# Vector engine's prologue loop: order of the modulation-column add, the low-part split of the activations and the modulated input tile

A Trainium2 kernel in raw Bass, reviewed for correctness before it was run.

## The reference

~~~python
import jax, jax.numpy as jnp
from jax import lax
import numpy as np
D_MODEL = 2048
BATCH = 1
SEQ = 1024
DEPTH = 1
POOL_WINDOWS = (2, 4, 8, 16)
POOL_GROUPS = 4
POOL_GROUP_DIM = D_MODEL // 8
POOL_WIDTH = POOL_GROUPS * POOL_GROUP_DIM
MAX_POOL_WINDOW = 16
HEAD_DIM = 64
N_Q_HEADS = D_MODEL // 128
N_KV_HEADS = 4
Q_PER_KV = N_Q_HEADS // N_KV_HEADS
ATTN_WIDTH = N_Q_HEADS * HEAD_DIM
KV_WIDTH = N_KV_HEADS * HEAD_DIM
WINDOW = 128
BLOCK = 128
N_BRANCHES = 2
DEEPNORM_ALPHA = (2 * DEPTH) ** 0.25
DEEPNORM_BETA = (8 * DEPTH) ** -0.25
LN_EPS = 1e-5
OFF_PGATE = POOL_WIDTH
OFF_Q = 2 * POOL_WIDTH
OFF_K = OFF_Q + ATTN_WIDTH
OFF_V = OFF_K + KV_WIDTH
OFF_AGATE = OFF_V + KV_WIDTH
OFF_MERGE = OFF_AGATE + ATTN_WIDTH
N_IN = OFF_MERGE + N_BRANCHES * D_MODEL
kernel_name = "hybrid_pool_swa_sink_gated_deepnorm"
def _layernorm(x, g, b):
    xf = x.astype(jnp.float32)
    mu = jnp.mean(xf, axis=-1, keepdims=True)
    var = jnp.mean(jnp.square(xf - mu), axis=-1, keepdims=True)
    return ((xf - mu) * lax.rsqrt(var + LN_EPS) * g + b).astype(x.dtype)
def _pool_mixer(p, w_grp, scale):
    B, S, _ = p.shape
    cs = jnp.cumsum(p.astype(jnp.float32), axis=1)
    cs = jnp.pad(cs, ((0, 0), (MAX_POOL_WINDOW, 0), (0, 0)))
    pos = jnp.arange(S)
    pooled = []
    for g, w in enumerate(POOL_WINDOWS):
        lo, hi = g * POOL_GROUP_DIM, (g + 1) * POOL_GROUP_DIM
        win_sum = cs[:, MAX_POOL_WINDOW:, lo:hi] - cs[:, MAX_POOL_WINDOW - w:MAX_POOL_WINDOW - w + S, lo:hi]
        count = jnp.minimum(pos + 1, w).astype(jnp.float32)[None, :, None]
        pooled.append(win_sum / count)
    pooled = jnp.concatenate(pooled, axis=-1).astype(p.dtype) - p
    pooled = pooled.reshape(B, S, POOL_GROUPS, POOL_GROUP_DIM)
    mixed = jnp.einsum('bsgc,gcd->bsgd', pooled, w_grp).reshape(B, S, POOL_WIDTH)
    return mixed * scale
def _sliding_window_attention(q, k, v, sinks):
    B, S, _ = q.shape
    nb = S // BLOCK
    qb = q.reshape(B, nb, BLOCK, N_KV_HEADS, Q_PER_KV, HEAD_DIM)
    kb = k.reshape(B, nb, BLOCK, N_KV_HEADS, HEAD_DIM)
    vb = v.reshape(B, nb, BLOCK, N_KV_HEADS, HEAD_DIM)
    def with_prev(t):
        prev = jnp.pad(t[:, :-1], ((0, 0), (1, 0), (0, 0), (0, 0), (0, 0)))
        return jnp.concatenate([prev, t], axis=2)
    kw, vw = with_prev(kb), with_prev(vb)
    scores = jnp.einsum('bnqhgd,bnkhd->bnhgqk', qb, kw).astype(jnp.float32) * (HEAD_DIM ** -0.5)
    qi = jnp.arange(BLOCK)[:, None]
    kj = jnp.arange(2 * BLOCK)[None, :]
    rel = BLOCK + qi - kj
    band = (rel >= 0) & (rel < WINDOW)
    key_pos = jnp.arange(nb)[:, None] * BLOCK - BLOCK + kj
    valid = band[None] & (key_pos >= 0)[:, None, :]
    scores = jnp.where(valid[None, :, None, None], scores, -jnp.inf)
    sink = sinks.astype(jnp.float32).reshape(N_KV_HEADS, Q_PER_KV)[None, None, :, :, None, None]
    m = jnp.maximum(jnp.max(scores, axis=-1, keepdims=True), sink)
    e = jnp.exp(scores - m)
    probs = (e / (jnp.sum(e, axis=-1, keepdims=True) + jnp.exp(sink - m))).astype(v.dtype)
    o = jnp.einsum('bnhgqk,bnkhd->bnqhgd', probs, vw)
    return o.reshape(B, S, ATTN_WIDTH)
def _layer(x, c, w_ada, b_ada, w_in, w_pool_grp, pool_scale, sinks, w_pool_up, w_attn_up, w_out, ln_g, ln_b):
    mod = jax.nn.silu(c) @ w_ada + b_ada
    shift, scale, gate = jnp.split(mod, 3, axis=-1)
    u = x * (1 + scale[:, None, :]) + shift[:, None, :]
    h = u @ w_in
    p_in, p_gate, q, k, v, a_gate, g_merge = jnp.split(
        h, [OFF_PGATE, OFF_Q, OFF_K, OFF_V, OFF_AGATE, OFF_MERGE], axis=-1)
    y_pool = _pool_mixer(p_in, w_pool_grp, pool_scale) * jax.nn.silu(p_gate)
    y_attn = _sliding_window_attention(q, k, v, sinks) * jax.nn.silu(a_gate)
    g_pool, g_attn = jnp.split(jax.nn.sigmoid(g_merge), N_BRANCHES, axis=-1)
    merged = g_pool * (y_pool @ w_pool_up) + g_attn * (y_attn @ w_attn_up)
    out = merged @ w_out
    return _layernorm(DEEPNORM_ALPHA * x + gate[:, None, :] * out, ln_g, ln_b)
def setup_inputs(seed: int = 0) -> dict:
    key = jax.random.key(seed)
    ks = jax.random.split(key, 14)
    D = D_MODEL
    f32 = jnp.float32
    nrm = lambda k, shape, s: jax.random.normal(k, shape, f32) * s
    col_scale = jnp.ones((N_IN,), f32).at[OFF_V:OFF_AGATE].set(DEEPNORM_BETA)
    return {
        "x": nrm(ks[0], (BATCH, SEQ, D), 1.0),
        "c": nrm(ks[1], (BATCH, D), 1.0),
        "w_ada": nrm(ks[2], (DEPTH, D, 3 * D), D ** -0.5),
        "b_ada": nrm(ks[3], (DEPTH, 3 * D), 0.02),
        "w_in": nrm(ks[4], (DEPTH, D, N_IN), D ** -0.5) * col_scale,
        "w_pool_grp": nrm(ks[5], (DEPTH, POOL_GROUPS, POOL_GROUP_DIM, POOL_GROUP_DIM), POOL_GROUP_DIM ** -0.5),
        "pool_scale": 1.0 + nrm(ks[6], (DEPTH, POOL_WIDTH), 0.1),
        "sinks": nrm(ks[7], (DEPTH, N_Q_HEADS), 1.0),
        "w_pool_up": nrm(ks[8], (DEPTH, POOL_WIDTH, D), POOL_WIDTH ** -0.5 * DEEPNORM_BETA),
        "w_attn_up": nrm(ks[9], (DEPTH, ATTN_WIDTH, D), ATTN_WIDTH ** -0.5 * DEEPNORM_BETA),
        "w_out": nrm(ks[10], (DEPTH, D, D), D ** -0.5 * DEEPNORM_BETA),
        "ln_g": 1.0 + nrm(ks[11], (DEPTH, D), 0.05),
        "ln_b": nrm(ks[12], (DEPTH, D), 0.02),
    }
def reference(x, c, w_ada, b_ada, w_in, w_pool_grp, pool_scale, sinks, w_pool_up, w_attn_up, w_out, ln_g, ln_b):
    for l in range(DEPTH):
        x = _layer(x, c, w_ada[l], b_ada[l], w_in[l], w_pool_grp[l], pool_scale[l], sinks[l],
                   w_pool_up[l], w_attn_up[l], w_out[l], ln_g[l], ln_b[l])
    return x
_drawn_inputs = setup_inputs
def setup_inputs(seed=0):
    import zlib
    import numpy as np
    out = dict(_drawn_inputs(seed))
    spreads = {}
    factors = {'b_ada': 8.0, 'pool_scale': 6.125, 'sinks': 8.0, 'ln_b': 2.909}
    for name, (base, spread) in spreads.items():
        noise = np.random.default_rng([zlib.crc32(name.encode()), seed]).standard_normal(out[name].shape)
        drawn = base * np.exp(spread * noise) if base else spread * noise
        out[name] = __import__('jax').numpy.asarray(drawn.astype(out[name].dtype))
    for name, factor in factors.items():
        out[name] = (out[name] * factor).astype(out[name].dtype)
    return out
~~~

## The kernel before

This version passed the check below.

Parts that the change does not touch are left out, as marked.

~~~python
from contextlib import ExitStack
import concourse.bass as bass
from concourse import mybir
F32 = mybir.dt.float32
F32R = mybir.dt.float32r
ALU = mybir.AluOpType
ACT = mybir.ActivationFunctionType
AX = mybir.AxisListType
P = 128
D = 2048
S = 1024
NK = D // P
POOL_WINDOWS = (2, 4, 8, 16)
PAD = 16
PW = 1024
AW = 1024
KVW = 256
HD = 64
BLK = 128
NB = S // BLK
QG = 4
OFF_PGATE = PW
OFF_Q = 2 * PW
OFF_K = OFF_Q + AW
OFF_V = OFF_K + KVW
OFF_AGATE = OFF_V + KVW
OFF_MERGE = OFF_AGATE + AW
ALPHA = 2.0 ** 0.25
EPS = 1e-5
MASKED = -1e30
GC = 256
HS = S // 2
NPAIR = 8
RING = 4
G_V, G_PIN, G_SILU, G_Q, G_MERGE, G_UP, G_OUT = 1, 2, 6, 14, 18, 34, 42
READ_UP = 4 * G_MERGE
OC = 512
NOUT = 8
LN_SLOT = (1, 2, 0, 1)
DIRECT = 4
REST_AT = 1
LAG = 2
PASSES = ((0, 0), (0, 1), (1, 0))
# ... lines 44 to 47 left out
def hybrid_layer(nc, x, c, w_ada, b_ada, w_in, w_pool_grp, pool_scale, sinks,
                 w_pool_up, w_attn_up, w_out, ln_g, ln_b, out):
    with ExitStack() as ctx:
        def sb(name, shape, dt=F32):
            return ctx.enter_context(nc.sbuf_tensor(name, shape, dt))
        def sem(name):
            return ctx.enter_context(nc.semaphore(name))
        def scratch(name, shape):
            return nc.dram_tensor(name, shape, F32, kind="Internal").ap()
# ... lines 57 to 65 left out
        with nc.sbuf_tensor("act_raw", [P, 2, NK, S], F32) as act_raw:
# ... lines 67 to 74 left out
        ctanh = sb("ctanh", [P, 16])
        bias_mod = sb("bias_mod", [P, NK, 2])
        bias_gate = sb("bias_gate", [P, NK])
        mod = sb("mod", [P, NK, 2])
        gcol = sb("gcol", [P, NK])
        pscale = sb("pscale", [P, 8])
# ... lines 81 to 87 left out
        with nc.sbuf_tensor("R2", [P, 5120], F32) as R2:
            pass
        with nc.sbuf_tensor("pooled", [P, 2, 2, S], F32R) as pooled, \
                nc.sbuf_tensor("wg", [P, 2, 2, 256], F32R) as wg:
            pass
        with nc.sbuf_tensor("qs", [P, 2, QG * BLK], F32R) as qs, \
                nc.sbuf_tensor("ks", [P, 2, 2 * BLK], F32R) as ks, \
                nc.sbuf_tensor("vz", [P, 2, 2, 2, P], F32R) as vz, \
                nc.sbuf_tensor("pt", [P, 2, 2, QG * BLK], F32R) as pt:
# ... lines 97 to 108 left out
        PB = PAD + S
# ... lines 110 to 128 left out
        ps = ctx.enter_context(nc.psum_tensor("ps", [P, 8, 512], F32))
# ... lines 130 to 145 left out
        acc_made = sem("acc_made")
        mod_done = sem("mod_done")
        mod_made = sem("mod_made")
        u_made = sem("u_made")
        a_hi = sem("a_hi")
# ... lines 151 to 222 left out
        IN, PUP, AUP, OUT = range(4)
# ... lines 224 to 231 left out
        def _(sp):
# ... lines 233 to 241 left out
            def load_ada(k):
                prev = before(ada_slot, k)
                for s, off in ((0, D), (1, 0)):
                    if prev is not None:
                        sp.wait_ge(mod_done, 2 * prev + s + 1)
                    sp.dma_start(ada_slots[ada_slot[k]][:, s], ada_v[:, :, off + k * P:off + (k + 1) * P]).then_inc(
                        ada_landed[ada_slot[k]][s], 16)
# ... lines 249 to 259 left out
            with sp.Fori(0, 4) as i:
                for j in range(NPAIR):
                    load_pair(i + G_PIN, j, IN, i * GC, 2 * j)
            sp.wait_ge(mod_done, 2 * NK)
            for part, off in ((0, OFF_PGATE), (1, OFF_AGATE)):
                with sp.Fori(0, 4) as i:
# ... lines 266 to 473 left out
        def _(pe):
# ... lines 475 to 527 left out
            for k in range(NK + LAG):
# ... lines 529 to 533 left out
                def mod_columns():
                    for s in range(2):
# ... lines 536 to 538 left out
                        nc.tensor.matmul(ps[:, 5, s:s + 1], acc[:, k % 2, s, :], ones[:], start=False, stop=True,
                                         skip_group_check=True).then_inc(mod_done, 1)
                def turn_rest():
                    pe.wait_ge(mod_made, k + 1)
                    turn_x(k, 1).then_inc(x_turned, 1)
                columns = []
# ... lines 545 to 703 left out
                            lambda a: act[:, a, k, 0:HS],
                            k == 0, k == NK - 1, done=gemm_done if k == NK - 1 else None)
        @block.scalar
        def _(act_e):
            def hi_pair(q0, i):
                s = i % RING
                act_e.wait_ge(w_landed[s], q0 * (16 // RING) + 16 * (i // RING + 1))
                wait(act_e, w_used, q0 + (i - RING + 1))
                nc.scalar.copy(wsp[:, s, 0].rearrange("p k n -> p (k n)"),
                               wraw[:, s].rearrange("p k n -> p (k n)")).then_inc(w_hi, 1)
            def group(g, hooks=None):
                for i in range(NPAIR):
                    hi_pair(first_pair(g), i + 3)
                    if hooks and i in hooks:
                        hooks[i]()
            def out_group(og, hooks=None, last=False):
                for i in range(NK):
                    if not last or i + 3 < NK:
                        hi_pair(first_out(og), i + 3)
                    if hooks and i in hooks:
                        hooks[i]()
            act_e.wait_ge(cols_t, 1)
            nc.scalar.activation(ctanh[:], ps[:, 7, 0:16], ACT.Tanh, scale=0.5).then_inc(c_tanh, 1)
            act_e.wait_ge(cols_c, 6)
            for k in range(NK + 1):
                def ada_products(s):
                    if k < NK:
                        act_e.wait_ge(ada_landed[ada_slot[k]][s], 16 * uses(ada_slot, k))
                        for t in range(DIRECT, 16):
                            w = ada_slots[ada_slot[k]][:, s, t, :]
                            ins = nc.scalar.activation(w, w, ACT.Identity, scale=csb[:, t:t + 1])
                        ins.then_inc(ada_mult, 1)
                for s in range(2):
                    ada_products(s)
                if k >= 1:
                    act_e.wait_ge(u_made, k)
                    nc.scalar.copy(act[:, 0, k - 1, :], u32).then_inc(a_hi, 1)
                if k % 2 == 1:
                    hi_pair(0, k - 1)
                    hi_pair(0, k)
            for i in range(3):
                hi_pair(0, 2 * NPAIR + i)
            group(G_V)
            with act_e.Fori(0, 4) as i:
                group(i + G_PIN)
            with act_e.Fori(0, 8) as i:
                def gate_mult(m):
                    def go():
                        act_e.wait_ge(agate_landed[m], i * 16 + 16)
                        for t in range(16):
                            ins = nc.scalar.activation(adag[:, m, t, :], adag[:, m, t, :], ACT.Identity,
                                                       scale=csb[:, t:t + 1])
                        ins.then_inc(gmult, 1)
                    return go
                group(i + G_SILU, {2: gate_mult(0), 5: gate_mult(1)})
                for b in range(4):
                    act_e.wait_ge(gemm_done, (i + G_SILU) * 4 + (1 + b))
                    act_e.wait_ge(dve_read, (i + G_SILU) * 4 + (b - 3))
                    nc.scalar.activation(tanhb[:, b], ps[:, b, :], ACT.Tanh, scale=0.5).then_inc(tanh_made, 1)
            with act_e.Fori(0, 4) as i:
                def split_wg():
                    act_e.wait_ge(wg_landed, i * 16 + 16)
                    nc.scalar.copy(wg[:, 0].rearrange("p c n -> p (c n)"),
                                   wgraw.rearrange("p c n -> p (c n)")).then_inc(wg_hi, 1)
                def split_pooled(kc):
                    def go():
                        act_e.wait_ge(win_made, 2 * i + (kc + 1))
                        nc.scalar.copy(pooled[:, 0, kc, :], win[1][:, PAD:]).then_inc(pooled_hi, 1)
                    return go
                group(i + G_Q, {0: split_wg, 2: split_pooled(0), 4: split_pooled(1)})
            def merge_group(n, p, it, extra={}):
                first = isinstance(n, int) and n == 0
                hfs = slice(1, 2) if first else slice(0, 2)
                keys = slice(BLK, 2 * BLK) if first else slice(0, 2 * BLK)
                def tidx(par, hf):
                    return 2 * it + par if first else 4 * it - 4 + (2 * par + hf)
                def split_qkv():
                    act_e.wait_ge(q_landed, it * 64 + 64)
                    if not first or it:
                        act_e.wait_ge(pv_done, 2 * it if first else 4 * it - 4)
                    nc.scalar.copy(qs[:, 0], qraw.rearrange("p g n -> p (g n)"))
                    nc.scalar.copy(ks[:, 0, keys], kraw[:, keys])
                    for par in range(2):
                        cs = slice(par * HD, (par + 1) * HD)
                        ins = nc.scalar.copy(vz[:, 0, par, hfs, cs], vraw[:, hfs, cs])
                    ins.then_inc(qkv_hi, 1)
                def exps(par):
                    act_e.wait_ge(neg_made, 2 * it + par + 1)
                    for g in range(QG):
                        nc.scalar.activation(prob[:, par, g, keys], prob[:, par, g, keys], ACT.Exp,
                                             bias=small[:, 4 * par + 1, g:g + 1],
                                             accum_out=small[:, 4 * par + 2, g:g + 1])
                    act_e.wait_ge(dsink_made, 2 * it + par + 1)
                    nc.scalar.activation(small[:, 4 * par + 3], small[:, 4 * par + 3], ACT.Exp).then_inc(exp_made, 1)
                def pt_split(par, hf):
                    if first and hf == 0:
                        return
                    act_e.wait_ge(turned, tidx(par, hf) + 1)
                    if first:
                        wait(act_e, pv_done, tidx(par, hf))
                    else:
                        wait(act_e, pv_done, tidx(par, hf) - 1)
                    nc.scalar.copy(pt[:, hf, 0], ps[:, 6, :]).then_inc(pt_hi, 1)
                def step(i):
                    return lambda: [f() for f in {
                        0: [split_qkv], 2: [lambda: exps(0)], 3: [lambda: exps(1)],
                        4: [lambda: pt_split(0, 0)], 5: [lambda: pt_split(0, 1)],
                        6: [lambda: pt_split(1, 0)], 7: [lambda: pt_split(1, 1)]}.get(i, []) + extra.get(i, [])]
                group(it + G_MERGE, {i: step(i) for i in range(NPAIR)})
                for b in range(4):
                    act_e.wait_ge(gemm_done, it * 4 + (4 * G_MERGE + 1 + b))
                    act_e.wait_ge(stored[b], it * 16 + 16 * G_MERGE)
                    nc.scalar.activation(stage[:, b], ps[:, b, :], ACT.Tanh, scale=0.5).then_inc(act_read, 1)
            act_e.wait_ge(vz_zeroed, 1)
            merge_group(0, 0, 0)
            merge_group(0, 1, 1)
            with act_e.Fori(1, NB - 1) as n:
                merge_group(n, 0, 2 * n)
                merge_group(n, 1, 2 * n + 1)
            def fill_hi(f, last_user):
                slot = fill_slot[f]
                act_e.wait_ge(fill_landed[slot], 16 * uses(fill_slot, f))
                act_e.wait_ge(w_used, first_pair(last_user) + (f % NK) // 2 + 1)
                nc.scalar.copy(act[:, 0, f % NK, :], fill_raw[slot]).then_inc(a_hi, 1)
            def y_fill(f):
                return lambda: fill_hi(f, G_UP - 1)
            def m_fill(f):
                return lambda: fill_hi(f, G_OUT - 1)
            merge_group(NB - 1, 0, 2 * NB - 2)
            merge_group(NB - 1, 1, 2 * NB - 1,
                        {i: [y_fill(NK + 2 * i - 8), y_fill(NK + 2 * i - 7)] for i in range(4, 8)})
            group(G_UP, {i: (lambda i=i: (y_fill(NK + 8 + 2 * i)(), y_fill(NK + 9 + 2 * i)())) for i in range(4)})
            with act_e.Fori(1, 7) as i:
                group(i + G_UP)
            group(G_OUT - 1, {i: (lambda i=i: (m_fill(2 * NK + 2 * i - 8)(), m_fill(2 * NK + 2 * i - 7)()))
                              for i in range(4, 8)})
            def square_root(n):
                act_e.wait_ge(var_made, n + 1)
                nc.scalar.activation(lnc[:, 1], lnc[:, 0], ACT.Sqrt).then_inc(std_made, 1)
            def late(k):
                def go():
                    act_e.wait_ge(late_landed[k % 2], 16 * (k // 2 + 1))
                    if k == 0:
                        act_e.wait_ge(w_used, first_out(4))
                    nc.scalar.copy(act[:, 0, k, 0:HS], lateraw[:, k % 2]).then_inc(late_hi, 1)
                return go
            out_group(0, {i: m_fill(2 * NK + 8 + i) for i in range(8)})
            for og in range(1, 4):
                out_group(og)
            out_group(4, {1: lambda: square_root(0)})
            out_group(5, {k: late(k) for k in range(NK)})
            out_group(6, last=True)
            for t in range(4):
                square_root(1 + t)
        @block.vector
        def _(dve):
            links = [0]
            def link(ins):
                links[0] += 1
                ins.then_inc(chain, 1)
                dve.wait_ge(chain, links[0])
            def lo_pair(q0, i):
                s = i % RING
                dve.wait_ge(w_hi, q0 + (i + 1))
                nc.vector.tensor_tensor(wsp[:, s, 1], wraw[:, s], wsp[:, s, 0].bitcast(F32),
                                        ALU.subtract).then_inc(w_lo, 1)
            def group(g, hooks=None):
                for i in range(NPAIR):
                    lo_pair(first_pair(g), i + 3)
                    if hooks and i in hooks:
                        hooks[i]()
            def out_group(og, hooks=None, last=False):
                for i in range(NK):
                    if not last or i + 3 < NK:
                        lo_pair(first_out(og), i + 3)
                    if hooks and i in hooks:
                        hooks[i]()
            nc.vector.memset(ones[:], 1.0).then_inc(ones_made, 1)
            dve.wait_ge(c_tanh, 1)
            nc.vector.scalar_tensor_tensor(csb[:], ctanh[:], 1.0, ps[:, 7, 0:16], ALU.add, ALU.mult).then_inc(cols_c, 1)
            dve.wait_ge(cols_c, 1)
            nc.vector.tensor_scalar(csb[:], csb[:], 0.5, None, ALU.mult).then_inc(cols_c, 1)
            nc.vector.tensor_scalar(bias_mod[:, :, 0], ps[:, 7, 80:96], 1.0, None, ALU.add).then_inc(cols_c, 1)
            nc.vector.tensor_copy(bias_mod[:, :, 1], ps[:, 7, 64:80]).then_inc(cols_c, 1)
            nc.vector.tensor_copy(bias_gate[:], ps[:, 7, 96:112]).then_inc(cols_c, 1)
            nc.vector.tensor_scalar(pscale[:], ps[:, 7, 128:136], 0.5, None, ALU.mult).then_inc(cols_c, 1)
            dve.wait_ge(cols_c, 6)
            dve.wait_ge(consts, 21)
            link(nc.vector.reciprocal(corr[:], corr[:]))
            for g, w in enumerate(POOL_WINDOWS):
                nc.vector.tensor_scalar(corr[:, g], corr[:, g], float(w), 1.0, ALU.mult, ALU.max)
            for k in range(NK + 1):
                def ada_sum(s):
                    if k < NK:
                        dve.wait_ge(ada_mult, 2 * k + s + 1)
                        nc.vector.tensor_reduce(acc[:, k % 2, s, :],
                                                ada_slots[ada_slot[k]][:, s, DIRECT:, :].rearrange("p t d -> p d t"),
                                                AX.X, ALU.add).then_inc(acc_made, 1)
                for s in range(2):
                    ada_sum(s)
                if k >= 1:
                    dve.wait_ge(a_hi, k)
                    nc.vector.tensor_tensor(act[:, 1, k - 1, :], u32, act[:, 0, k - 1, :].bitcast(F32),
                                            ALU.subtract).then_inc(a_lo, 1)
                if k < NK:
                    dve.wait_ge(mod_done, 2 * k + 2)
                    nc.vector.tensor_tensor(mod[:, k, :], ps[:, 5, 0:2], bias_mod[:, k, :], ALU.add).then_inc(mod_made, 1)
                    dve.wait_ge(mod_made, k + 1)
                    dve.wait_ge(x_turned, k + 1)
                    for h in range(2):
                        ins = nc.vector.tensor_scalar(u32[:, h * HS:(h + 1) * HS], ps[:, 4 + h, :], mod[:, k, 0:1],
                                                      mod[:, k, 1:2], ALU.mult, ALU.add)
                    ins.then_inc(u_made, 1)
                if k % 2 == 1:
                    lo_pair(0, k - 1)
                    lo_pair(0, k)
            for i in range(3):
                lo_pair(0, 2 * NPAIR + i)
            for b in range(4):
                dve.wait_ge(gemm_done, b + 1)
                nc.vector.tensor_copy(stage0[:, b], ps[:, b, :]).then_inc(dve_read, 1)
            for b in range(2):
                dve.wait_ge(gemm_done, 5 + b)
                nc.vector.tensor_copy(stage[:, b], ps[:, 6 + b, :]).then_inc(dve_read, 1)
            group(G_V)
            for b in range(2):
                dve.wait_ge(gemm_done, 7 + b)
                nc.vector.tensor_copy(stage[:, 2 + b], ps[:, 4 + b, :]).then_inc(dve_read, 1)
            def copy_banks(g):
                for b in range(4):
                    dve.wait_ge(gemm_done, g * 4 + (1 + b))
                    dve.wait_ge(stored[b], g * 16)
                    nc.vector.tensor_copy(stage[:, b], ps[:, b, :]).then_inc(dve_read, 1)
            with dve.Fori(0, 4) as i:
                group(i + G_PIN)
                copy_banks(i + G_PIN)
            with dve.Fori(0, 8) as i:
                def gate_sum(m):
                    dve.wait_ge(gmult, 2 * i + (m + 1))
                    nc.vector.tensor_reduce(acc[:, m, 0, :], adag[:, m].rearrange("p t d -> p d t"),
                                            AX.X, ALU.add).then_inc(acc_made, 1)
                def gate_col(m):
                    dve.wait_ge(gmod_done, 2 * i + (m + 1))
                    nc.vector.tensor_tensor(gcol[:, bass.ds(2 * i + m, 1)], ps[:, 6, m:m + 1],
                                            bias_gate[:, bass.ds(2 * i + m, 1)], ALU.add).then_inc(gcol_made, 1)
                group(i + G_SILU, {3: lambda: gate_sum(0), 6: lambda: (gate_col(0), gate_sum(1))})
                for b in range(4):
                    dve.wait_ge(tanh_made, i * 4 + (b + 1))
                    dve.wait_ge(stored[b], (i + G_SILU) * 16)
                    nc.vector.scalar_tensor_tensor(stage[:, b], tanhb[:, b], 1.0, ps[:, b, :], ALU.add, ALU.mult
                                                   ).then_inc(dve_read, 1)
                gate_col(1)
            dve.wait_ge(gcol_made, 16)
            nc.vector.tensor_scalar(gcol[:], gcol[:], 0.5, None, ALU.mult).then_inc(gcol_made, 1)
            nc.vector.memset(praw[:, :, 0:PAD], 0.0)
            dve.wait_ge(grow_t, 1)
            nc.vector.tensor_copy(rows[0:16, 0, :], ps[0:16, 7, 0:P]).then_inc(grow_c, 1)
            for g, w in enumerate(POOL_WINDOWS):
                def wg_split():
                    dve.wait_ge(wg_hi, g + 1)
                    nc.vector.tensor_tensor(wg[:, 1], wgraw, wg[:, 0].bitcast(F32), ALU.subtract).then_inc(wg_lo, 1)
                def pool_window(kc):
                    dve.wait_ge(p_landed, 16 * (g + 1))
                    wait(dve, pooled_lo, 2 * g + kc)
                    src, width, n = praw[:, kc], 1, g
                    while width < w:
                        dst = win[1] if n % 2 == 0 else win[0]
                        lo = 2 * width - 1
                        link(nc.vector.tensor_tensor(dst[:, lo:], src[:, lo:], src[:, lo - width:PB - width], ALU.add))
                        src, width, n = dst, 2 * width, n - 1
                    link(nc.vector.tensor_tensor(src[:, PAD:2 * PAD], src[:, PAD:2 * PAD], corr[:, g], ALU.mult))
                    nc.vector.scalar_tensor_tensor(win[1][:, PAD:], src[:, PAD:], 1.0 / w, praw[:, kc, PAD:],
                                                   ALU.mult, ALU.subtract).then_inc(win_made, 1)
                def pooled_split(kc):
                    dve.wait_ge(pooled_hi, 2 * g + kc + 1)
                    nc.vector.tensor_tensor(pooled[:, 1, kc], win[1][:, PAD:], pooled[:, 0, kc].bitcast(F32),
                                            ALU.subtract).then_inc(pooled_lo, 1)
                def mixed():
                    dve.wait_ge(ps_landed, 16 * (g + 1))
                    for b in range(4):
                        dve.wait_ge(mix_done, 4 * g + b + 1)
                        nc.vector.scalar_tensor_tensor(psilu[:, b], ps[:, 4 + b, :],
                                                       pscale[:, 2 * g + b // 2:2 * g + b // 2 + 1], psilu[:, b],
                                                       ALU.mult, ALU.mult).then_inc(mix_read, 1)
                group(g + G_Q, {0: lambda: (wg_split(), pool_window(0)),
                                2: lambda: (pooled_split(0), pool_window(1)),
                                4: lambda: pooled_split(1), 7: mixed})
                copy_banks(g + G_Q)
            nc.vector.memset(vz[:].bitcast(F32), 0.0).then_inc(vz_zeroed, 1)
            def merge_group(n, p, it, extra={}):
                first = isinstance(n, int) and n == 0
                hfs = slice(1, 2) if first else slice(0, 2)
                keys = slice(BLK, 2 * BLK) if first else slice(0, 2 * BLK)
                def tidx(par, hf):
                    return 2 * it + par if first else 4 * it - 4 + (2 * par + hf)
                def qkv_split():
                    dve.wait_ge(qkv_hi, it + 1)
                    nc.vector.tensor_tensor(qs[:, 1], qraw.rearrange("p g n -> p (g n)"), qs[:, 0].bitcast(F32),
                                            ALU.subtract)
                    nc.vector.tensor_tensor(ks[:, 1, keys], kraw[:, keys], ks[:, 0, keys].bitcast(F32), ALU.subtract)
                    for par in range(2):
                        cs = slice(par * HD, (par + 1) * HD)
                        ins = nc.vector.tensor_tensor(vz[:, 1, par, hfs, cs], vraw[:, hfs, cs],
                                                      vz[:, 0, par, hfs, cs].bitcast(F32), ALU.subtract)
                    ins.then_inc(qkv_lo, 1)
                def maxima(par):
                    dve.wait_ge(qk_done, 2 * it + par + 1)
                    dve.sem_inc(dve_steps, 1)
                    for g in range(QG):
                        off = (g % 2) * 2 * BLK
                        hd = (2 * p + par) * QG + g
                        ins = nc.vector.tensor_tensor_reduce(
                            out=prob[:, par, g, keys], in0=ps[:, 4 + g // 2, off + keys.start:off + keys.stop],
                            in1=mask[:, keys], scale=HD ** -0.5, scalar=sink[:, hd:hd + 1], op0=ALU.add,
                            op1=ALU.max, accum_out=small[:, 4 * par, g:g + 1])
                    ins.then_inc(max_made, 1)
                    dve.wait_ge(max_made, 2 * it + par + 1)
                    nc.vector.tensor_scalar(small[:, 4 * par + 1], small[:, 4 * par], -1.0, None, ALU.mult
                                            ).then_inc(neg_made, 1)
                    h0 = (2 * p + par) * QG
                    nc.vector.tensor_tensor(small[:, 4 * par + 3], sink[:, h0:h0 + QG], small[:, 4 * par],
                                            ALU.subtract).then_inc(dsink_made, 1)
                def normalise(par):
                    dve.wait_ge(exp_made, 2 * it + par + 1)
                    nc.vector.tensor_tensor(small[:, 4 * par + 2], small[:, 4 * par + 2], small[:, 4 * par + 3],
                                            ALU.add).then_inc(den_made, 1)
                    dve.wait_ge(den_made, 2 * it + par + 1)
                    nc.vector.reciprocal(small[:, 4 * par + 2], small[:, 4 * par + 2]).then_inc(rden_made, 1)
                    dve.wait_ge(rden_made, 2 * it + par + 1)
                    for g in range(QG):
                        ins = nc.vector.tensor_scalar(prob[:, par, g, keys], prob[:, par, g, keys],
                                                      small[:, 4 * par + 2, g:g + 1], None, ALU.mult)
                    ins.then_inc(prob_made, 1)
                def pt_split(par, hf):
                    if first and hf == 0:
                        return
                    dve.wait_ge(pt_hi, tidx(par, hf) + 1)
                    nc.vector.tensor_tensor(pt[:, hf, 1], ps[:, 6, :], pt[:, hf, 0].bitcast(F32), ALU.subtract
                                            ).then_inc(pt_lo, 1)
                def step(i):
                    return lambda: [f() for f in {
                        0: [qkv_split], 1: [lambda: maxima(0)], 3: [lambda: maxima(1), lambda: normalise(0)],
                        4: [lambda: pt_split(0, 0), lambda: normalise(1)], 5: [lambda: pt_split(0, 1)],
                        6: [lambda: pt_split(1, 0)], 7: [lambda: pt_split(1, 1)]}.get(i, []) + extra.get(i, [])]
                group(it + G_MERGE, {i: step(i) for i in range(NPAIR)})
                dve.wait_ge(pv_done, 2 * it + 2 if first else 4 * it)
                dve.wait_ge(asilu_landed, it * 32 + 32)
                wait(dve, yatt_stored, it * 32)
                nc.vector.scalar_tensor_tensor(yst.rearrange("p g n -> p (g n)"), ps[:, 7, :], 0.5,
                                               asilu.rearrange("p g n -> p (g n)"), ALU.mult, ALU.mult
                                               ).then_inc(yatt_made, 1)
            merge_group(0, 0, 0)
            merge_group(0, 1, 1)
            with dve.Fori(1, NB - 1) as n:
                merge_group(n, 0, 2 * n)
                merge_group(n, 1, 2 * n + 1)
            def fill_lo(f):
                def go():
                    dve.wait_ge(a_hi, f + 1)
                    nc.vector.tensor_tensor(act[:, 1, f % NK], fill_raw[fill_slot[f]],
                                            act[:, 0, f % NK].bitcast(F32), ALU.subtract).then_inc(a_lo, 1)
                return go
            def gated(i, which):
                dve.wait_ge(tg_landed[which], i * 16 + 16)
                for b in range(4):
                    t, h = b // 2, b % 2
                    cs = slice(h * HS, (h + 1) * HS)
                    dve.wait_ge(gemm_done, i * 8 + (READ_UP + 64 + 4 * which + b + 1))
                    nc.vector.scalar_tensor_tensor(tgate[which][:, t, cs], tgate[which][:, t, cs], 1.0,
                                                   ps[:, 4 * which + b, :], ALU.add, ALU.mult).then_inc(dve_read, 1)
            def up_group(i, hooks):
                inner = hooks.get(4)
                group(i + G_UP, hooks | {4: lambda: (gated(i, 0), inner and inner())})
                gated(i, 1)
                dve.wait_ge(dve_read, i * 8 + (READ_UP + 8))
                for b in range(4):
                    t, h = b // 2, b % 2
                    cs = slice(h * HS, (h + 1) * HS)
                    nc.vector.tensor_tensor(tgate[1][:, t, cs], tgate[1][:, t, cs], tgate[0][:, t, cs], ALU.add
                                            ).then_inc(m_made, 1)
            merge_group(NB - 1, 0, 2 * NB - 2)
            merge_group(NB - 1, 1, 2 * NB - 1,
                        {i: [fill_lo(NK + 2 * i - 8), fill_lo(NK + 2 * i - 7)] for i in range(4, 8)})
            up_group(0, {i: (lambda i=i: (fill_lo(NK + 8 + 2 * i)(), fill_lo(NK + 9 + 2 * i)())) for i in range(4)})
            with dve.Fori(1, 7) as i:
                up_group(i, {})
            up_group(7, {i: (lambda i=i: (fill_lo(2 * NK + 2 * i - 8)(), fill_lo(2 * NK + 2 * i - 7)()))
                         for i in range(4, 8)})
            def residual(og, tiles):
                h, c = og // 4, og % 4
                cols = slice(c * OC, (c + 1) * OC)
                bank = 4 * (og % 2)
                dve.wait_ge(x_in_z[c], 16 * (h + 1))
                for t in tiles:
                    dve.wait_ge(gemm_done, READ_UP + 128 + 4 * og + t + 1)
                    nc.vector.tensor_tensor(ps[:, bank + t, :], ps[:, bank + t, :], gateb[:, cols], ALU.mult
                                            ).then_inc(zg_made, 1)
                for t in tiles:
                    dve.wait_ge(zg_made, 4 * og + t + 1)
                    nc.vector.scalar_tensor_tensor(z[:, t, cols], z[:, t, cols], ALPHA, ps[:, bank + t, :],
                                                   ALU.mult, ALU.add).then_inc(dve_read, 1)
            def statistics(og, tiles):
                c = og % 4
                for t in tiles:
                    dve.wait_ge(dve_read, READ_UP + 64 + 4 * og + t + 1)
                    ins = nc.vector.bn_stats(stats[:, t, c, :], z[:, t, c * OC:(c + 1) * OC])
                link(ins)
            def norm_columns(n, tiles):
                for t in tiles:
                    ins = nc.vector.bn_aggr(mv[:, t], stats[:, t].rearrange("p a s -> p (a s)"))
                link(ins)
                nc.vector.tensor_scalar(lnc[:, 0], mv[:, :, 1], EPS, None, ALU.add).then_inc(var_made, 1)
                dve.wait_ge(std_made, n + 1)
                link(nc.vector.reciprocal(lnc[:, 2], lnc[:, 1]))
                link(nc.vector.tensor_tensor(lnc[:, 3], lnc[:, 2], lnc[:, 2], ALU.mult))
                link(nc.vector.tensor_tensor(lnc[:, 3], lnc[:, 3], lnc[:, 0], ALU.mult))
                link(nc.vector.tensor_scalar(lnc[:, 3], lnc[:, 3], -0.5, 1.5, ALU.mult, ALU.add))
                link(nc.vector.tensor_tensor(lnc[:, 4], lnc[:, 2], lnc[:, 3], ALU.mult))
            def scaled(t, cols, g):
                return nc.vector.scalar_tensor_tensor(z[:, t, cols], z[:, t, cols], mv[:, t, 0:1], g,
                                                      ALU.subtract, ALU.mult)
            def shifted(t, cols, b):
                nc.vector.scalar_tensor_tensor(z[:, t, cols], z[:, t, cols], lnc[:, 4, t:t + 1], b,
                                               ALU.mult, ALU.add).then_inc(zb_made, 1)
            def norm_scale(cc):
                def go():
# ... lines 1130 to 1172 left out
_INS = ["x", "c", "w_ada", "b_ada", "w_in", "w_pool_grp", "pool_scale", "sinks", "w_pool_up", "w_attn_up",
        "w_out", "ln_g", "ln_b"]
_OUT = ((1, S, D), "float32")
def kernel(**inputs):
# ... lines 1177 to 1182 left out
    for name in _INS:
        a = _np.ascontiguousarray(inputs[name])
        arrays[f"in_{name}_dram"] = a
        args.append(nc.dram_tensor(f"in_{name}_dram", a.shape, _mybir.dt.from_np(a.dtype), kind="ExternalInput").ap())
    args.append(nc.dram_tensor("out_0_dram", _OUT[0], _mybir.dt.from_np(_np.dtype(_OUT[1])), kind="ExternalOutput").ap())
# ... lines 1188 to 1191 left out
~~~

## The change

The prologue produces one 128-row slice of the modulated input per trip. PE forms the shift and scale columns, Vector adds their biases into `mod`, PE then transposes the rest of x into bank 5, and Vector writes `u32`, which is split into high and low parts. The change issues the `mod` add before the low split of the previous slice. PE's `turn_rest`, which waits on `mod_made`, can then start without waiting for Scalar's high copy and Vector's subtract, so the second transpose overlaps that subtract.

~~~diff
--- before.py
+++ after.py
@@ -900,15 +900,16 @@
                                                 ada_slots[ada_slot[k]][:, s, DIRECT:, :].rearrange("p t d -> p d t"),
                                                 AX.X, ALU.add).then_inc(acc_made, 1)
                 for s in range(2):
                     ada_sum(s)
+                if k < NK:
+                    dve.wait_ge(mod_done, 2 * k + 2)
+                    nc.vector.tensor_tensor(mod[:, k, :], ps[:, 5, 0:2], bias_mod[:, k, :], ALU.add).then_inc(mod_made, 1)
                 if k >= 1:
                     dve.wait_ge(a_hi, k)
                     nc.vector.tensor_tensor(act[:, 1, k - 1, :], u32, act[:, 0, k - 1, :].bitcast(F32),
                                             ALU.subtract).then_inc(a_lo, 1)
                 if k < NK:
-                    dve.wait_ge(mod_done, 2 * k + 2)
-                    nc.vector.tensor_tensor(mod[:, k, :], ps[:, 5, 0:2], bias_mod[:, k, :], ALU.add).then_inc(mod_made, 1)
                     dve.wait_ge(mod_made, k + 1)
                     dve.wait_ge(x_turned, k + 1)
                     for h in range(2):
                         ins = nc.vector.tensor_scalar(u32[:, h * HS:(h + 1) * HS], ps[:, 4 + h, :], mod[:, k, 0:1],
~~~

## The check

The check is the build for the chip, then a run in the instruction-level simulator with its race detector on. The run must end, and the outputs must be finite and agree with the reference within bounds. The ways it can end:

A. it passes
B. a data race: two accesses to the same memory (SBUF, PSUM or DRAM) that nothing orders, a PSUM bank conflict among them
C. a semaphore race: a wait that different increments can meet, or an increment or clear that is not ordered with a wait and can change what the wait sees
D. deadlock or hang: instructions wait on each other for ever, whether the build finds the cycle, the simulator stops, or the run times out
E. NaN or inf turns up in an output or on the way
F. wrong values: finite, but they differ from the reference by more than the check allows
G. a read of memory that was never written or still holds another tile's data, or an access out of bounds
H. the build refuses the kernel: no space, an operand or instruction that the hardware rules do not allow, or a check of the builder such as low-precision accumulation
I. the chip stops the program with an error

## The review, before the run

**Deadlock.** The new edge is that `a_lo` = k now follows `mod_done` >= 2k+2, which PE's trip k supplies.
- PE's loop is `range(NK + LAG)` with LAG = 2, so its GEMM in trip k takes slice k-2. That needs `a_lo` >= k-1, made in Vector's trip k-1.
- `mod_columns` of trip k also needs the sums of trip k, which still come first on Vector, and presumably `u_made` >= k from trip k-1.
- `lo_pair(0, k-1)` and `lo_pair(0, k)` close odd trips. Slices 2m and 2m+1 appear to use pairs 2m and 2m+1, ready at the end of trip 2m+1 and first needed in PE trip 2m+2.
- Scalar's trip k needs `u_made` >= k and then raises `a_hi` to k. Nothing there waits on `a_lo`.

No cycle appears, though part of PE's loop is not shown.

**Counts.** Nothing is added or removed. `mod_made` still reaches 16, `a_lo` 16 in this loop, `u_made` 16 and `mod_done` 32. Each has one incrementing engine and rises in order, so no new semaphore race appears.

**PSUM bank 5.** PE writes columns 0:2, Vector reads them after `mod_done` >= 2k+2, and PE overwrites the bank only after `pe.wait_ge(mod_made, k + 1)`. Vector reads the transposes after `x_turned` >= k+1. This is safe and unchanged.

**`mod`.** It is written by the add and read as a pointer scalar after `dve.wait_ge(mod_made, k + 1)`. This is safe.

**`acc` and the ada slots.** Their reuse hangs on `mod_done`, whose producers did not move. This is safe.

**`u32`, the place that deserves least trust.** There is one buffer of 1024 columns.
- Vector writes it in trip k-1.
- Scalar reads it and raises `a_hi` to k, and Vector waits for that. The cross-engine read is safe.
- Vector reads it in the `act[:, 1, k - 1, :]` subtract and overwrites it in the two `tensor_scalar` instructions of the same trip.

Before the change, the order on Vector was subtract, `mod` add, `wait_ge(mod_made, k + 1)`, write. The add stood after the subtract, so its completion covered the subtract's. That wait served two purposes: `mod` read after write, and `u32` write after read.

Now the order is add, subtract, `wait_ge(mod_made, k + 1)`, `wait_ge(x_turned, k + 1)`, write. The add raises `mod_made` to k+1 before the subtract is issued. `x_turned` = k+1 follows PE's wait on that same value, so it says nothing about the subtract either.

The subtract raises `a_lo` to k, but Vector never waits on `a_lo` here. At k = 1, `mod_made` reaches 2, the subtract reads `u32` for slice 0, both waits can already hold, and `u32[:, 0:512]` is rewritten. The pattern recurs for k = 1 to 15.

Program order alone remains. The Trainium skill's "VectorE: DVE Perf Modes" page says the pipeline drain is not a visibility fence and that a same-engine read after write needs a semaphore. It does not grant an exemption for a write after a read.

The kernel itself orders the identical pattern. `pool_window` has `wait(dve, pooled_lo, 2 * g + kc)`, a wait on Vector's own semaphore, before rewriting the `win[1]` that `pooled_split` just read. No visible place in the passing version rewrites a buffer the same engine has just read without a wait that orders the two.

If the detector accepts in-order issue for a write after a read, the version passes. The values would most likely be right, since the subtract streams its input ahead of the later write. The missing remedy is `dve.wait_ge(a_lo, k)` before the `tensor_scalar` pair when k >= 1.

**Numerics, shapes, operands.** The instructions are unchanged, with no new operand form and no new uninitialised read.

Chances: A 32%, B 58%, C 2%, D 4%, E 0.5%, F 2%, G 0.5%, H 0.5%, I 0.5%.

Forecast: B.

## The result

The version failed with a data race.

~~~text
RaceCondition: Single-core race (core 0)
WRITE(R2) without proper synchronization with prior op READ(R2) which is DVE instruction #21, but this WRITE is only synchronized with DVE instructions through #20.
Prior Instruction I-8524 : DVE TensorTensor wait:S[a_hi]>=1 out=[dt.float32r@act_set+16384:[[32768, 128], [1, 1024]]] in=[dt.float32@R2_set+2048:[[5120, 128], [1, 1024]], dt.float32@act_set:[[32768, 128], [1, 1024]]] op=AluOpType.subtract  update:S[a_lo]++1
Current Instruction I-8527 : DVE TensorScalarPtr wait:S[x_turned]>=2 out=[dt.float32@R2_set+2048:[[5120, 128], [1, 512]]] in=[dt.float32@ps_set+2048:[[4096, 128], [1, 512]], dt.float32@mod_set+2:[[32, 128], [1, 1]], dt.float32@mod_set+3:[[32, 128], [1, 1]]] op0=AluOpType.mult reverse0=False op1=AluOpType.add reverse1=False apply_transpose=False is_tensor_scalar_addr=False is_scalar_tensor_tensor=False is_tensor_tensor_scan=False negate_second_output=False 
~~~

## The repair

A later version passed the same check. Against the failing version:

~~~diff
--- before.py
+++ after.py
@@ -902,18 +902,19 @@
                 for s in range(2):
                     ada_sum(s)
                 if k < NK:
                     dve.wait_ge(mod_done, 2 * k + 2)
                     nc.vector.tensor_tensor(mod[:, k, :], ps[:, 5, 0:2], bias_mod[:, k, :], ALU.add).then_inc(mod_made, 1)
                 if k >= 1:
                     dve.wait_ge(a_hi, k)
                     nc.vector.tensor_tensor(act[:, 1, k - 1, :], u32, act[:, 0, k - 1, :].bitcast(F32),
                                             ALU.subtract).then_inc(a_lo, 1)
+                    dve.wait_ge(a_lo, k)
                 if k < NK:
                     dve.wait_ge(mod_made, k + 1)
                     dve.wait_ge(x_turned, k + 1)
                     for h in range(2):
                         ins = nc.vector.tensor_scalar(u32[:, h * HS:(h + 1) * HS], ps[:, 4 + h, :], mod[:, k, 0:1],
                                                       mod[:, k, 1:2], ALU.mult, ALU.add)
                     ins.then_inc(u_made, 1)
                 if k % 2 == 1:
                     lo_pair(0, k - 1)
~~~

## Why

**The fault.** `u32` is a single 1024-column buffer. Vector reads it in the low-part subtract and rewrites it in the same trip with the two `tensor_scalar` instructions. The change put the `mod` add, which raises `mod_made`, in front of that subtract. The waits before the rewrite stayed as they were: `dve.wait_ge(mod_made, k + 1)` and `dve.wait_ge(x_turned, k + 1)`.

Before the change, Vector's order was subtract, add, wait on the add, rewrite. Waiting for a later Vector instruction also covered the earlier subtract, so one wait served two orderings. After the change the order is add, subtract, wait on the add, rewrite. The wait now covers only work that precedes the subtract.

`x_turned` does not help. PE raises it in `turn_rest` after `pe.wait_ge(mod_made, k + 1)`, so it too leads back to the add.

**The tool's numbers.** The operands place the message in trip k = 1.
- The subtract waits `S[a_hi]>=1` and writes `act_set+16384`, which is `act[:, 1, 0, :]` (16 × 1024 = 16384).
- The rewrite waits `S[x_turned]>=2`, reads `ps_set+2048` (bank 4, so h = 0), and takes `mod_set+2` and `mod_set+3`, the two columns of `mod[:, 1, :]`.
- Both name `R2_set+2048`, where `u32` lies. The read spans 1024 columns and the write the first 512.

Counting Vector's engine instructions from 1, without waits:
- 1 to 7: the `ones` memset, two for `csb`, two for `bias_mod`, then `bias_gate` and `pscale`.
- 8 to 12: the reciprocal and four `corr` instructions.
- 13 to 17, trip 0: two sums, the add, two `tensor_scalar`.
- 18 to 21, trip 1: two sums, the add as 20, the subtract as 21.

This matches the message: the prior read is #21, and the write is synchronized only "through #20", the add. Trip 0 has no subtract, so trip 1 is the first where the fault can appear. By the code shown it recurs in trips 1 to 15; the message names trip 1 alone.

**The repair.** One line was added: `dve.wait_ge(a_lo, k)`, directly after the subtract. The subtract of trip k raises `a_lo` to k, so the wait is met only when that subtract has completed, and its read of `u32` with it.

This cures the ordering rather than silencing the check, because the missing edge now exists. It cannot block for ever on its own account: the increment comes from the instruction just before it on the same engine. In trip k = 16 it orders no rewrite of `u32` in this loop, since that branch needs `k < NK`.

The changed order itself is kept. The add still precedes the subtract, so PE's wait on `mod_made` still does not depend on that trip's subtract. The repaired version passed the check, so by that check the reordering was sound apart from the lost edge. No other line differs.

**What is not settled.** The failing run shows an ordering violation, not corrupted numbers. Whether the outputs would have agreed with the reference is not shown, and neither is whether either version is faster.

## On a chip

No run shown settles whether a chip would be harmed. The Trainium skill's "VectorE: DVE Perf Modes" page reports stale same-engine reads after a write when no semaphore stands between them, but gives no measurement of a write after a read. From the code, the rewrite follows a subtract that reads the same columns in the same direction, so corruption looks unlikely; that is inference.

## The review in hindsight

The forecast and the place were right. The deciding step was to ask what the one remaining wait covers: "The add stood after the subtract, so its completion covered the subtract's. That wait served two purposes". The review then saw that "The add raises `mod_made` to k+1 before the subtract is issued" and closed the other route, `x_turned`, through PE's wait on the same value. The tool's "through #20" is the same statement. The review also named trip k = 1, the columns `u32[:, 0:512]` and the wait that the repair added.

Its doubt was whether the detector would accept in-order issue for a write after a read on one engine, and it kept 32% for a pass on that ground. The page it cited left that open. The best evidence against a pass was the wait on `pooled_lo` in `pool_window`, which orders the same pattern and which the review quoted. Its remark that the values would most likely be right was not tested by the run.

## What to carry to other kernels

Before moving an instruction that raises a semaphore, list everything that waits on it, and for each wait list the earlier instructions of that engine which the increment also covered. An instruction that ends up behind the increment loses that cover; where a later access relied on it and no other wait supplies the order, a wait that covers that instruction's completion, or an explicit drain, is needed. This includes write after read on one engine: the race detector here did not take Vector's program order as enough, and a wait on the reader's own semaphore removed the report.
